# Ordering of the Vector engine's combine step against attention work that shares its storage, in a Strassen-style projection pipeline

A Trainium2 kernel in raw Bass, reviewed for correctness before it was run.

## The reference

~~~python
import math
import jax, jax.numpy as jnp
from jax import lax
import numpy as np
D_MODEL = 2048
BATCH = 1
SEQ = 512
DEPTH = 1
CHUNK = 64
D_MIX = D_MODEL
SB_HEADS = 8
SB_HEAD_DIM = 128
D_SB = SB_HEADS * SB_HEAD_DIM
POOL_WINDOWS = (2, 4, 8, 16)
POOL_GROUPS = len(POOL_WINDOWS)
D_POOL = D_MIX - D_SB
POOL_GROUP = D_POOL // POOL_GROUPS
D_IN = 4 * D_SB + 2 * D_POOL
Q_BLOCK = 128
EPS = 1e-6
kernel_name = "hybrid_stickbreak_pool_block"
def _rmsnorm(x, gain):
    x32 = x.astype(jnp.float32)
    y = x32 * lax.rsqrt(jnp.mean(x32 * x32, axis=-1, keepdims=True) + EPS)
    return (y * gain.astype(jnp.float32)).astype(x.dtype)
def _stick_breaking(q, k, v):
    b, h, s, dh = q.shape
    nb = s // Q_BLOCK
    scale = 1.0 / math.sqrt(dh)
    k_pos = jnp.arange(s, dtype=jnp.int32)
    q_blocks = q.reshape(b, h, nb, Q_BLOCK, dh).transpose(2, 0, 1, 3, 4)
    starts = jnp.arange(nb, dtype=jnp.int32) * Q_BLOCK
    def block(args):
        q_blk, start = args
        q_pos = start + jnp.arange(Q_BLOCK, dtype=jnp.int32)
        z = jnp.einsum('bhqd,bhkd->bhqk', q_blk, k,
                       preferred_element_type=jnp.float32) * scale
        mask = k_pos[None, :] < q_pos[:, None]
        log_keep = jnp.where(mask, jax.nn.log_sigmoid(-z), 0.0)
        log_after = lax.cumsum(log_keep, axis=3, reverse=True) - log_keep
        a = jnp.where(mask, jnp.exp(jax.nn.log_sigmoid(z) + log_after), 0.0)
        return jnp.einsum('bhqk,bhkd->bhqd', a.astype(v.dtype), v)
    out = lax.map(block, (q_blocks, starts))
    return out.transpose(1, 2, 0, 3, 4).reshape(b, h, s, dh)
def _multiscale_pool(u, w_pool, pool_scale):
    b, s, _ = u.shape
    u32 = u.astype(jnp.float32)
    c = jnp.cumsum(u32, axis=1)
    t = jnp.arange(s, dtype=jnp.int32)
    outs = []
    for g, w in enumerate(POOL_WINDOWS):
        sl = slice(g * POOL_GROUP, (g + 1) * POOL_GROUP)
        cg = c[:, :, sl]
        lag = jnp.pad(cg[:, :s - w], ((0, 0), (w, 0), (0, 0)))
        count = jnp.minimum(t + 1, w).astype(jnp.float32)[None, :, None]
        mixed = (cg - lag) / count - u32[:, :, sl]
        outs.append(jnp.einsum('bsc,cd->bsd', mixed, w_pool[g].astype(jnp.float32)))
    y = jnp.concatenate(outs, axis=-1) * pool_scale.astype(jnp.float32)
    return y.astype(u.dtype)
def setup_inputs(seed: int = 0) -> dict:
    key = jax.random.key(seed)
    ks = jax.random.split(key, 8)
    x = jax.random.normal(ks[0], (BATCH, SEQ, D_MODEL), jnp.float32)
    pre_norm_gain = 1.0 + 0.05 * jax.random.normal(ks[1], (DEPTH, D_MODEL), jnp.float32)
    w_in = jax.random.normal(ks[2], (DEPTH, D_MODEL, D_IN), jnp.float32) * D_MODEL ** -0.5
    w_pool = jax.random.normal(ks[3], (DEPTH, POOL_GROUPS, POOL_GROUP, POOL_GROUP), jnp.float32) * POOL_GROUP ** -0.5
    pool_scale = 1.0 + 0.1 * jax.random.normal(ks[4], (DEPTH, D_POOL), jnp.float32)
    w_out = jax.random.normal(ks[5], (DEPTH, D_MIX, D_MODEL), jnp.float32) * D_MIX ** -0.5
    post_norm_gain = 1.0 + 0.05 * jax.random.normal(ks[6], (DEPTH, D_MODEL), jnp.float32)
    return {"x": x, "pre_norm_gain": pre_norm_gain, "w_in": w_in, "w_pool": w_pool,
            "pool_scale": pool_scale, "w_out": w_out, "post_norm_gain": post_norm_gain}
def reference(x, pre_norm_gain, w_in, w_pool, pool_scale, w_out, post_norm_gain):
    b, s, _ = x.shape
    split_at = [D_SB, 2 * D_SB, 3 * D_SB, 4 * D_SB, 4 * D_SB + D_POOL]
    h = x
    for layer in range(DEPTH):
        hn = _rmsnorm(h, pre_norm_gain[layer])
        proj = jnp.einsum('bsd,de->bse', hn, w_in[layer])
        q, k, v, g_a, u_b, g_b = jnp.split(proj, split_at, axis=-1)
        def heads(t):
            return t.reshape(b, s, SB_HEADS, SB_HEAD_DIM).transpose(0, 2, 1, 3)
        y_a = _stick_breaking(heads(q), heads(k), heads(v))
        y_a = y_a.transpose(0, 2, 1, 3).reshape(b, s, D_SB) * jax.nn.silu(g_a)
        y_b = _multiscale_pool(u_b, w_pool[layer], pool_scale[layer]) * jax.nn.silu(g_b)
        mix = jnp.concatenate([y_a, y_b], axis=-1)
        out = jnp.einsum('bse,ed->bsd', mix, w_out[layer])
        h = h + _rmsnorm(out, post_norm_gain[layer])
    return h
_drawn_inputs = setup_inputs
def setup_inputs(seed=0):
    import zlib
    import numpy as np
    out = dict(_drawn_inputs(seed))
    spreads = {}
    factors = {}
    for name, (base, spread) in spreads.items():
        noise = np.random.default_rng([zlib.crc32(name.encode()), seed]).standard_normal(out[name].shape)
        drawn = base * np.exp(spread * noise) if base else spread * noise
        out[name] = __import__('jax').numpy.asarray(drawn.astype(out[name].dtype))
    for name, factor in factors.items():
        out[name] = (out[name] * factor).astype(out[name].dtype)
    return out
~~~

## The kernel before

This version read memory that it had not written, or went out of bounds:

~~~text
RuntimeError: Attempt to read data for sbuf tensor tri_hi (id: 45) accessed memory that's potentially conflicting with
  - k_raw (line 78, 
~~~

Parts that the change does not touch are left out, as marked.

~~~python
from contextlib import ExitStack
import concourse.bass as bass
from concourse import mybir
F32 = mybir.dt.float32
F32R = mybir.dt.float32r
ACT = mybir.ActivationFunctionType
ALU = mybir.AluOpType
AX_X = mybir.AxisListType.X
P = 128
BANK = 512
SEQ = 512
D = 2048
KT = D // P
HEADS = 8
HD = 128
D_SB = HEADS * HD
GROUPS = 4
WINDOWS = (2, 4, 8, 16)
MAX_WINDOW = WINDOWS[-1]
TT = SEQ // P
CHUNK = 2048
KC = CHUNK // BANK
KK = KT // KC
PER_HEAD = 5
HEAD_CHUNKS = PER_HEAD * HEADS
OUT_CHUNKS = (D // BANK) * KK
SCALE = float(HD) ** -0.5
EPS = 1e-6
WIDTH = [SEQ - P * b for b in range(TT)]
START = [0, BANK, 2 * BANK, BANK + WIDTH[1]]
TRI_COLS = sum(WIDTH)
PRODUCTS = 7
A11, R1, S2, S4, S3, A12, A22 = range(PRODUCTS)
HALF = SEQ // 2
KH = KT // 2
OPERAND = KH * HALF
QUARTER = KH * P
UNITS = HEAD_CHUNKS // 2
UNIT_KINDS = PER_HEAD
LAST_UNIT = UNITS - 1
V_STEPS = KT
V_ORDER = [k + half for k in range(KH) for half in (0, KH)]
STEPS = V_STEPS + PRODUCTS * UNITS
RAW_SLOTS = 7
HI_SLOTS = 3
X_SLOTS = 4
ROLE = [[2, 6, 0, 4, 3, 5, 1]]
# ... lines 48 to 50 left out
OUT_KK = (0, 2, 3, 1)
MIX_ORDER = (0, 1, 2, 3, 8, 9, 10, 11, 12, 13, 4, 5, 6, 14, 15, 7)
OUT_HALVES = 2 * OUT_CHUNKS
ROW_HALVES = 2 * TT
OUT_SLOTS = 4
# ... lines 56 to 73 left out
TURN = slot_turns()
def hybrid_layer(nc, xT, x, pre_gain, w_v, w_heads, w_pool, pool_scale, w_out, post_gain, out):
    with ExitStack() as ctx:
        def sb(name, shape, dt=F32, scope=ctx):
            return scope.enter_context(nc.sbuf_tensor(name, shape, dt))
        def sem(name):
            return ctx.enter_context(nc.semaphore(name))
        rstd_dram = nc.dram_tensor("rstd_dram", (SEQ,), F32, kind="Internal").ap()
# ... lines 82 to 150 left out
        ps = ctx.enter_context(nc.psum_tensor("ps", [P, 8 * BANK], F32))
# ... lines 152 to 154 left out
        Y = 3
        ACC = 4
        POOL = 6
        V_BANK = ((ACC, ACC + 1, 2, 0), (1, Y, POOL, POOL + 1))
# ... lines 159 to 213 left out
        weights_ready = sem("weights_ready")
        y_done = sem("y_done")
        y_free = sem("y_free")
        gate_abs = sem("gate_abs")
# ... lines 218 to 242 left out
        POOL_CONSTS = 4
        FINAL_PIECES = 2
# ... lines 245 to 261 left out
        def unit_chunks(u):
            i, r = u // UNIT_KINDS, u % UNIT_KINDS
            h0, h1 = 2 * i, 2 * i + 1
            h = h1 if r >= 3 else h0
# ... lines 266 to 270 left out
        def unit_tiles(u):
            i, r = u // UNIT_KINDS, u % UNIT_KINDS
            h0, h1 = 2 * i, 2 * i + 1
            h = h1 if r >= 3 else h0
# ... lines 275 to 279 left out
        def p0_copy(u):
            return work[:, 0:HALF] if u % UNIT_KINDS == 0 else unit_tiles(u)[0][:, 0:HALF]
        block = ctx.enter_context(nc.Block())
        @block.sync
        def _(sp):
# ... lines 285 to 334 left out
            for u in range(LAST_UNIT):
                i, r = u // UNIT_KINDS, u % UNIT_KINDS
                if r == 3:
                    sp.wait_ge(y_done, 2 * i + 1)
                    load_wp(2 * i)
                for p, freed in ((0, 0), (4, 1), (3, 2), (5, 3)):
                    sp.wait_ge(step_done, step_of(u, freed) + 1)
                    if r == 3 and p == 5:
                        sp.wait_ge(pool_done, 2 * i + 1)
                        load_wp(2 * i + 1)
# ... lines 345 to 372 left out
        def _(act):
# ... lines 374 to 466 left out
            def copy_out(u, p):
                act.wait_ge(step_done, step_of(u, p) + 1)
                src = product_bank(step_of(u, p))
                if p == 0:
                    if u % UNIT_KINDS in (2, 4):
                        act.wait_ge(v_ready, u // UNIT_KINDS * 2 + u % UNIT_KINDS // 2)
                    act.activation(p0_copy(u), src, ACT.Copy).then_inc(copied, 1)
                elif p == 1:
# ... lines 475 to 507 left out
            def v_hi_of(h):
                if h == 0:
                    act.wait_ge(v_drained, 2 * TT)
                else:
                    act.wait_ge(y_done, h)
                act.activation(v_hi[:, :], mix_tile(h), ACT.Copy).then_inc(v_hi_done, 1)
            def gate_softplus(h, which):
                n = 2 * h + which
                u = h // 2 * UNIT_KINDS + (2, 4)[h % 2]
                act.wait_ge(combined, 3 * u + 2 + which)
                if which:
# ... lines 519 to 544 left out
            def o_hi_of(n):
                if n < OUT_SLOTS - 1:
                    act.wait_ge(step_done, step_of(LAST_UNIT, 4 + n) + 1)
                elif n == OUT_SLOTS - 1:
                    act.wait_ge(y_done, HEADS)
                else:
                    act.wait_ge(o_chunk_done, n - OUT_SLOTS + 1)
# ... lines 552 to 556 left out
            for u in range(UNITS):
                i, r = u // UNIT_KINDS, u % UNIT_KINDS
                h0, h1 = 2 * i, 2 * i + 1
                last = u == LAST_UNIT
                for p in range(PRODUCTS):
                    if p in (1, 2, 3):
                        copy_out(u, p - 1)
                    if p == 0 and u > 0:
                        copy_out(u - 1, 6)
                    if step_of(u, p) + 2 < STEPS:
                        w_hi_of(step_of(u, p) + 2)
                    if u == 0 and p < 3:
                        for s in ((2, 3), (0, 1), (2, 3))[p]:
                            v_drain(int(p > 0), s)
# ... lines 571 to 598 left out
                            weights_hi_of(h0)
                        if p == 3:
                            mixed_hi_of(2 * i)
                        if p == 5:
                            v_hi_of(h1)
                        if p == 6:
                            gate_softplus(h0, 0)
                    if r == 3:
                        if p == 1:
                            gate_sigmoid(h0, 0)
                            wp_hi_of(2 * i)
                        if p == 3:
                            gate_softplus(h0, 1)
                        if p == 5:
                            gate_sigmoid(h0, 1)
                            mixed_hi_of(2 * i + 1)
                        if p == 6:
                            k_hi_of(h1, u)
                    if r == 4:
                        if p == 0:
                            q_hi_of(h1, u - 1)
                        if p == 2:
                            softplus_exp(h1)
                        if p == 3:
                            softplus_ln(h1)
                            wp_hi_of(2 * i + 1)
                        if p == 5:
                            softplus_hi_of(h1)
                        if p == 6:
                            gate_softplus(h1, 0)
                    if last:
                        if p == 1:
                            mix_hi_of(0)
                        if p == 4:
                            for k in (1, 2, 3):
                                mix_hi_of(k)
                        if p == 5:
                            o_hi_of(0)
                        if p == 6:
                            o_hi_of(1)
                            for k in (8, 9):
                                mix_hi_of(k)
            h = HEADS - 1
            copy_out(LAST_UNIT, 6)
            gate_sigmoid(h, 0)
            mix_hi_of(10)
            mix_hi_of(11)
            weights_exp_of(h)
            gate_softplus(h, 1)
            weights_hi_of(h)
            gate_sigmoid(h, 1)
            for k in (12, 13, 4, 5, 6):
                mix_hi_of(k)
            o_hi_of(2)
            for k in (14, 15, 7):
                mix_hi_of(k)
            o_hi_of(3)
            def rows_square(s, dc):
                act.wait_ge(rows_done, TT * dc + s + 1)
                act.activation((work if s % 2 else gate_work)[:, :], rows_bank(dc, s), ACT.Square,
                               accum_out=out_ss[:, 4 * s + dc:4 * s + dc + 1]).then_inc(rows_squared, 1)
            for n in range(2, OUT_CHUNKS - KK):
                if n + 2 < OUT_CHUNKS - 1 and n > 1:
                    if n + 2 >= OUT_SLOTS:
                        o_hi_of(n + 2)
                if n == OUT_CHUNKS - KK - 1:
                    o_hi_of(OUT_CHUNKS - 2)
                if n % KK == KK - 1:
                    for s in range(TT):
                        rows_square(s, n // KK)
            o_hi_of(OUT_CHUNKS - 1)
            for s in range(TT):
                rows_square(s, TT - 1)
        @block.vector
        def _(dve):
            dve.memset(neg_half[:, :], -0.5).then_inc(vec_const, 1)
            dve.memset(ones_col[:, :], 1.0).then_inc(vec_const, 1)
            VEC = 2
            def x_lo_of(i):
                k = V_ORDER[i]
                dve.wait_ge(x_hi_done, i + 1)
                dve.scalar_tensor_tensor(x_lo[i % X_SLOTS][:, :], mix_tile(k), pre_gain_col[:, k:k + 1],
                                         x_hi[i % X_SLOTS][:, :].bitcast(F32),
                                         ALU.mult, ALU.subtract).then_inc(x_split, 1)
            def w_lo_of(g):
                dve.wait_ge(w_hi_done, g + 1)
                slot = step_slot(g)
                dve.tensor_tensor(raw_slot(raw_lo, slot), raw_slot(raw, slot), hi_slot(g).bitcast(F32),
                                  ALU.subtract).then_inc(w_split, 1)
            def w_sum(u, p):
                def landed(at):
                    dve.wait_ge(raw_loaded[ROLE[u][at]], TURN[u, at])
                if p == 1:
                    dve.wait_ge(step_done, step_of(u - 1, 4) + 1 if u else 14)
                    landed(0)
                    landed(4)
                    a, b, count = 0, 4, 1
                elif p == 2:
                    dve.wait_ge(step_done, step_of(u - 1, 5) + 1 if u else 15)
                    landed(3)
                    dve.wait_ge(w_summed, 4 * u + 1)
                    a, b = 1, 3
                elif p == 6:
                    dve.wait_ge(step_done, step_of(u - 1, 6) + 1 if u else 16)
                    landed(5)
                    dve.wait_ge(w_summed, 4 * u + 2)
                    a, b = 2, 5
                else:
                    a, b = 4, 3
                dve.tensor_tensor(raw_slot(raw, ROLE[u][p]), raw_slot(raw, ROLE[u][a]),
                                  raw_slot(raw, ROLE[u][b]), ALU.add).then_inc(w_summed, 1)
            def pairs(t, q, half, tok):
                k = half * KH + 2 * q
                return t[:, k * SEQ:(k + 2) * SEQ].rearrange(
                    "p (k t) -> p k t", k=2)[:, :, tok * HALF:(tok + 1) * HALF]
            def operand(t, op, q):
                a = op * OPERAND + 2 * q * HALF
                return t[:, a:a + 2 * HALF]
            def split3(t):
                return t.rearrange("p (k t) -> p k t", k=2)
            def hn_of(q):
                if q == 0:
                    dve.wait_ge(rstd_spread, 16)
                for k in (2 * q, 2 * q + 1, KH + 2 * q, KH + 2 * q + 1):
                    dve.scalar_tensor_tensor(mix_tile(k), mix_tile(k), pre_gain_col[:, k:k + 1],
                                             rstd_rows[:, :], ALU.mult, ALU.mult).then_inc(hn_done, 1)
                dve.wait_ge(hn_done, 4 * (q + 1))
                dve.tensor_tensor(split3(sum1[:, :]), pairs(mix, q, 1, 1), pairs(mix, q, 0, 1),
                                  ALU.subtract).then_inc(a_summed, 1)
            def a_lo_raw(q):
                dve.wait_ge(a_summed, 4 * q + 1)
                dve.scalar_tensor_tensor(split3(sum2[:, :]), split3(sum1[:, :]), -1.0,
                                         pairs(mix, q, 0, 0), ALU.mult,
                                         ALU.subtract).then_inc(a_summed, 1)
                a21 = pairs(mix, q, 0, 1)
                dve.tensor_tensor(a21, pairs(mix, q, 0, 0), a21, ALU.subtract).then_inc(a_summed, 1)
                for n, (op, half, tok) in enumerate(((A11, 0, 0), (A12, 1, 0), (A22, 1, 1))):
                    dve.wait_ge(a_hi_done, PRODUCTS * q + n + 1)
                    dve.tensor_tensor(split3(operand(a_lo, op, q)), pairs(mix, q, half, tok),
                                      split3(operand(a_hi, op, q)).bitcast(F32),
                                      ALU.subtract).then_inc(a_split, 1)
            def a_lo_sums(q):
                dve.wait_ge(a_hi_done, PRODUCTS * q + 4)
                dve.tensor_tensor(operand(a_lo, R1, q), sum1[:, :], operand(a_hi, R1, q).bitcast(F32),
                                  ALU.subtract).then_inc(a_split, 1)
                a12 = pairs(mix, q, 1, 0)
                dve.wait_ge(a_summed, 4 * q + 2)
                dve.scalar_tensor_tensor(a12, a12, -1.0, split3(sum2[:, :]), ALU.mult,
                                         ALU.subtract).then_inc(a_summed, 1)
                dve.wait_ge(a_hi_done, PRODUCTS * q + 5)
                dve.tensor_tensor(operand(a_lo, S2, q), sum2[:, :], operand(a_hi, S2, q).bitcast(F32),
                                  ALU.subtract).then_inc(a_split, 1)
                for n, (op, half, tok) in enumerate(((S3, 0, 1), (S4, 1, 0))):
                    dve.wait_ge(a_hi_done, PRODUCTS * q + 6 + n)
                    dve.tensor_tensor(split3(operand(a_lo, op, q)), pairs(mix, q, half, tok),
                                      split3(operand(a_hi, op, q)).bitcast(F32),
                                      ALU.subtract).then_inc(a_split, 1)
            dve.wait_ge(gain_loaded, 16)
            x_lo_of(0)
            dve.wait_ge(w0_hi_done, 1)
            dve.tensor_tensor(raw_lo[:, 0:BANK], raw[:, 0:BANK], w_hi[:, 0:BANK].bitcast(F32),
                              ALU.subtract).then_inc(w0_split, 1)
            dve.wait_ge(w_hi_done, 1)
            dve.tensor_tensor(raw_lo[:, BANK:2 * BANK], raw[:, BANK:2 * BANK],
                              w_hi[:, BANK:2 * BANK].bitcast(F32), ALU.subtract).then_inc(w_split, 1)
            x_lo_of(1)
            w_lo_of(1)
            x_lo_of(2)
            for i in range(V_STEPS):
                if i + 3 < V_STEPS:
                    x_lo_of(i + 3)
                if i >= V_STEPS - 2:
                    w_sum(0, i - V_STEPS + 3)
                w_lo_of(i + 2)
                if i == 0:
                    dve.wait_ge(pool_const, 1)
                    dve.reciprocal(positions[:, :], positions[:, :]).then_inc(vec_const, 1)
                    dve.wait_ge(vec_const, VEC + 1)
                    for g, w in enumerate(WINDOWS):
                        dve.tensor_scalar(count_fix[:, g * MAX_WINDOW:(g + 1) * MAX_WINDOW],
                                          positions[:, :], float(w), 1.0, ALU.mult,
                                          ALU.max).then_inc(vec_const, 1)
                if i == 3:
                    dve.wait_ge(squared, TT)
                    dve.tensor_scalar(ms_col[:, :], ss_col[:, :], 1.0 / D, EPS, ALU.mult,
                                      ALU.add).then_inc(ms_ready, 1)
                q, part = (i - 4) // 3, (i - 4) % 3
                if i >= 4:
                    if part == 0:
                        hn_of(q)
                    if part == 1:
                        a_lo_raw(q)
                    if part == 2:
                        a_lo_sums(q)
            def combine(u, p):
                n1, n2 = unit_tiles(u)
                dve.wait_ge(step_done, step_of(u, p) + 1)
                src = product_bank(step_of(u, p))
                if p == 3:
                    dve.wait_ge(copied, 4 * u + 3)
                    if u % UNIT_KINDS in (2, 4):
                        dve.wait_ge(u_mixed, u // UNIT_KINDS * 2 + u % UNIT_KINDS // 2)
                    dve.tensor_tensor(n2[:, 0:HALF], p2_neg[:, :], src, ALU.subtract).then_inc(combined, 1)
                elif p == 4:
                    dve.tensor_tensor(n2[:, HALF:SEQ], p1_neg[:, :], src,
                                      ALU.subtract).then_inc(combined, 1)
                else:
                    dve.tensor_tensor(n1[:, 0:HALF], p0_copy(u), src, ALU.add).then_inc(combined, 1)
            def k_lo_of(h):
                dve.wait_ge(qk_hi_done, 2 * h + 1)
                dve.tensor_tensor(k_lo[:, :], k_raw[:, :], k_hi[:, :].bitcast(F32),
                                  ALU.subtract).then_inc(qk_ready, 1)
            def q_lo_of(h):
                dve.wait_ge(qk_hi_done, 2 * h + 2)
                dve.scalar_tensor_tensor(q_lo[:, :], q_raw[:, :], SCALE, q_hi[:, :].bitcast(F32),
                                         ALU.mult, ALU.subtract).then_inc(qk_ready, 1)
            def softplus_of(h):
                dve.wait_ge(z_ln, h + 1)
                dve.scalar_tensor_tensor(tri[:, :], scores, 0.0, tri[:, :],
                                         ALU.max, ALU.add).then_inc(softplus_done, 1)
            def softplus_lo_of(h):
                dve.wait_ge(softplus_hi, h + 1)
                dve.tensor_tensor(tri_lo[:, :], tri[:, :], tri_hi[:, :].bitcast(F32),
                                  ALU.subtract).then_inc(softplus_ready, 1)
            def weights_lo_of(h):
                dve.wait_ge(weights_hi, h + 1)
                dve.tensor_tensor(tri_lo[:, :], tri[:, :], tri_hi[:, :].bitcast(F32),
                                  ALU.subtract).then_inc(weights_ready, 1)
            def v_lo_of(h):
                dve.wait_ge(v_hi_done, h + 1)
                dve.tensor_tensor(v_lo[:, :], mix_tile(h), v_hi[:, :].bitcast(F32),
                                  ALU.subtract).then_inc(v_ready, 1)
            def y_of(h):
                dve.wait_ge(y_done, h + 1)
                dve.wait_ge(gate_done, 2 * h + 2)
                dve.tensor_tensor(mix_tile(h), bank(Y), mix_tile(h), ALU.mult).then_inc(y_free, 1)
            def gate_logsig_of(h, which):
                dve.wait_ge(gate_ln, 2 * h + which + 1)
                src = mix_tile(h if which else HEADS + h)
                dve.scalar_tensor_tensor(gate_work[:, :], src, 0.0, gate_work[:, :],
                                         ALU.min, ALU.subtract).then_inc(gate_logsig, 1)
            def gate_of(h, which):
                dve.wait_ge(gate_sig, 2 * h + which + 1)
                tile = mix_tile(h if which else HEADS + h)
                dve.tensor_tensor(tile, tile, gate_work[:, :], ALU.mult).then_inc(gate_done, 1)
            def u_window_of(z):
                u = z // 2 * UNIT_KINDS + 1
                src = mix_tile(HEADS + z)
                dve.wait_ge(copied, 4 * u + 4)
                dve.wait_ge(combined, 3 * u + 3)
                if z:
                    dve.wait_ge(pool_done, z)
                else:
                    dve.wait_ge(vec_const, VEC + 2 + GROUPS)
                dve.tensor_tensor_scan(cumsum[:, MAX_WINDOW:], ones_col[:, 0:1].to_broadcast([P, SEQ]),
                                       src, 0.0, ALU.mult, ALU.add).then_inc(u_summed, 1)
                lagged = MAX_WINDOW - WINDOWS[z // 2]
                dve.wait_ge(u_summed, z + 1)
                dve.tensor_tensor(work[:, :], cumsum[:, MAX_WINDOW:], cumsum[:, lagged:lagged + SEQ],
                                  ALU.subtract).then_inc(u_window, 1)
            def u_mixed_of(z):
                i = z // 2
                dve.wait_ge(u_window, z + 1)
                dve.tensor_tensor(work[:, 0:MAX_WINDOW], work[:, 0:MAX_WINDOW],
                                  count_fix[:, i * MAX_WINDOW:(i + 1) * MAX_WINDOW],
                                  ALU.mult).then_inc(u_fixed, 1)
                dve.wait_ge(u_fixed, z + 1)
                dve.scalar_tensor_tensor(work[:, :], work[:, :], 1.0 / WINDOWS[i], mix_tile(HEADS + z),
                                         ALU.mult, ALU.subtract).then_inc(u_mixed, 1)
            def mixed_lo_of(z):
                dve.wait_ge(mixed_hi_done, z + 1)
                dve.tensor_tensor(mixed_lo[:, :], work[:, :], mixed_hi[:, :].bitcast(F32),
                                  ALU.subtract).then_inc(mixed_ready, 1)
            def wp_lo_of(z):
                dve.wait_ge(wp_hi_done, z + 1)
                dve.tensor_tensor(wp_lo[:, :], wp_raw[:, :], wp_hi[:, :].bitcast(F32),
                                  ALU.subtract).then_inc(wp_ready, 1)
            def pool_of(i, t):
                rows = mix_tile(HEADS + 2 * i + t)
                if i == 0 and t == 0:
                    dve.wait_ge(scale_loaded, 16)
                dve.wait_ge(pool_done, 2 * i + 2)
                dve.wait_ge(gate_done, 2 * (2 * i + 1) + 1)
                dve.scalar_tensor_tensor(rows, bank(POOL + t), pool_scale_col[:, 2 * i + t:2 * i + t + 1],
                                         rows, ALU.mult, ALU.mult).then_inc(pool_free, 1)
            def mix_lo_of(k):
                dve.wait_ge(mix_hi_done, MIX_ORDER.index(k) + 1)
                dve.tensor_tensor(a_lo[:, k * SEQ:(k + 1) * SEQ], mix_tile(k),
                                  a_hi[:, k * SEQ:(k + 1) * SEQ].bitcast(F32),
                                  ALU.subtract).then_inc(mix_split, 1)
            def o_lo_of(n):
                for b in range(2):
                    j = 2 * n + b
                    cols = slice(b * QUARTER, (b + 1) * QUARTER)
                    dve.wait_ge(o_hi_done, j + 1)
                    dve.tensor_tensor(out_weights(a_lo, o_lo3, n % OUT_SLOTS)[:, cols],
                                      raw_slot(raw, half_slot(j)),
                                      out_weights(a_hi, o_hi3, n % OUT_SLOTS)[:, cols].bitcast(F32),
                                      ALU.subtract).then_inc(o_split, 1)
            for u in range(UNITS):
                i, r = u // UNIT_KINDS, u % UNIT_KINDS
                h0, h1 = 2 * i, 2 * i + 1
                last = u == LAST_UNIT
                for p in range(PRODUCTS):
                    if p in (4, 5, 6):
                        combine(u, p - 1)
                    if p == 0:
                        w_sum(u, 6)
                    if p == 1:
                        w_sum(u, 4)
                    if p in (5, 6) and not last:
                        w_sum(u + 1, p - 4)
                    if u == 0 and p == 1:
                        dve.memset(cumsum[:, 0:MAX_WINDOW], 0.0).then_inc(vec_const, 1)
                    if r == 0:
                        if i > 0:
                            if p == 0:
                                gate_logsig_of(h0 - 1, 0)
                            if p == 2:
                                gate_of(h0 - 1, 0)
                            if p == 3:
                                weights_lo_of(h0 - 1)
                            if p == 4:
                                gate_logsig_of(h0 - 1, 1)
                                pool_of(i - 1, 0)
                    if r == 1:
                        if p == 0:
                            k_lo_of(h0)
                            q_lo_of(h0)
                        if p == 2 and i > 0:
                            gate_of(h0 - 1, 1)
                            y_of(h0 - 1)
                        if p == 3:
                            v_lo_of(h0)
                            if i > 0:
                                pool_of(i - 1, 1)
                        if p == 4:
                            softplus_of(h0)
                        if p == 6:
                            softplus_lo_of(h0)
                    if r == 2:
                        if p == 1:
                            u_window_of(2 * i)
                        if p == 2:
                            u_mixed_of(2 * i)
                        if p == 3:
                            weights_lo_of(h0)
                        if p == 4:
                            mixed_lo_of(2 * i)
                    if r == 3:
                        if p == 0:
                            gate_logsig_of(h0, 0)
                        if p == 1:
                            wp_lo_of(2 * i)
                        if p == 2:
                            gate_of(h0, 0)
                        if p == 3:
                            u_window_of(2 * i + 1)
                        if p == 4:
                            gate_logsig_of(h0, 1)
                            u_mixed_of(2 * i + 1)
                        if p == 5:
                            v_lo_of(h1)
                    if r == 4:
                        if p == 0:
                            k_lo_of(h1)
                            q_lo_of(h1)
                        if p == 2:
                            gate_of(h0, 1)
                            y_of(h0)
                            mixed_lo_of(2 * i + 1)
                        if p == 3:
                            wp_lo_of(2 * i + 1)
                        if p == 4:
                            softplus_of(h1)
                        if p == 6:
                            softplus_lo_of(h1)
                    if step_of(u, p) + 2 < STEPS:
                        w_lo_of(step_of(u, p) + 2)
                    if last:
                        if p == 3:
                            mix_lo_of(0)
                        if p == 5:
                            o_lo_of(0)
                            mix_lo_of(1)
                            mix_lo_of(2)
                        if p == 6:
                            mix_lo_of(3)
            h = HEADS - 1
            gate_logsig_of(h, 0)
            o_lo_of(1)
            for k in (8, 9, 10, 11):
                mix_lo_of(k)
            gate_of(h, 0)
            gate_logsig_of(h, 1)
            weights_lo_of(h)
            pool_of(GROUPS - 1, 0)
            pool_of(GROUPS - 1, 1)
            gate_of(h, 1)
            for k in (12, 13, 4, 5, 6):
                mix_lo_of(k)
# ... lines 1000 to 1074 left out
        def _(pe):
# ... lines 1076 to 1081 left out
            def values_step(i):
# ... lines 1083 to 1106 left out
                for s in range(TT):
                    for g in range(2):
                        mm = three(bank(V_BANK[g][s]), both((xh, xl), s * P, (s + 1) * P),
                                   both((hi, lo), g * BANK, (g + 1) * BANK), False, i == V_STEPS - 1)
                        if i == V_STEPS - 1 and (s, g) != (TT - 1, 1):
                            mm.then_inc(v_rows_done, 1)
                mm.then_inc(step_done, 1)
            for i in range(V_STEPS):
                values_step(i)
            def product(u, p):
                g = step_of(u, p)
                pe.wait_ge(w_split, g + 1)
                if u == 0:
                    pe.wait_ge(a_split, PRODUCTS * 3 + (1, 4, 5, 7, 7, 7, 7)[p])
                    if p < 2:
                        pe.wait_ge(v_drained, p + 1)
                if p == 0 and u:
                    pe.wait_ge(combined, 3 * u)
                if p == 1 and u:
                    pe.wait_ge(copied, 4 * u)
                if p in (2, 3, 4):
# ... lines 1128 to 1132 left out
                for k in range(KH):
                    a = p * OPERAND + k * HALF
                    mm = three(dst, both((hi, lo), k * P, (k + 1) * P), both((a_hi, a_lo), a, a + HALF),
                               k == 0 and p in (0, 1, 5), k == KH - 1)
                mm.then_inc(step_done, 1)
            def tri_part(b, skip=0):
# ... lines 1139 to 1162 left out
            def weighted_values(h):
# ... lines 1164 to 1167 left out
                for b in range(TT):
                    a, z = tri_part(b)
                    mm = three(bank(Y)[:, b * P:], both((v_hi, v_lo), b * P, (b + 1) * P),
                               both((tri_hi, tri_lo), a, z), b == 0, b == TT - 1)
                mm.then_inc(y_done, 1)
            def pool_tiles(z):
                pe.wait_ge(mixed_ready, z + 1)
                pe.wait_ge(wp_ready, z + 1)
                if z % 2 == 0 and z:
                    pe.wait_ge(pool_free, z)
                for t in range(2):
# ... lines 1179 to 1181 left out
            for u in range(UNITS):
                i, r = u // UNIT_KINDS, u % UNIT_KINDS
                h0, h1 = 2 * i, 2 * i + 1
                for p in range(PRODUCTS):
                    product(u, p)
                    if r == 0 and i > 0:
                        if p == 0:
                            suffix_sums(h0 - 1)
                        if p == 3:
                            weighted_values(h0 - 1)
                    if r == 1 and p == 1:
                        qk(h0)
                    if r == 2:
                        if p == 0:
                            suffix_sums(h0)
                        if p == 3:
                            weighted_values(h0)
                    if r == 3 and p == 2:
                        pool_tiles(2 * i)
                    if r == 4:
# ... lines 1202 to 1206 left out
            def rows_tile(dc, s, c):
# ... lines 1208 to 1210 left out
                for k in range(KC):
                    a = (OUT_KK[c] * KC + k) * SEQ + s * P
                    mm = three(rows_bank(dc, s), both(acts, a, a + P),
                               both((hi, lo), k * BANK, (k + 1) * BANK),
                               c == 0 and k == 0, c == KK - 1 and k == KC - 1)
                return mm
            def mix_needed(c):
# ... lines 1218 to 1235 left out
            for n in range(2, OUT_CHUNKS - KK):
# ... lines 1237 to 1240 left out
                for s in range(TT):
                    if c == 0 and dc == 1 and s == Y:
                        pe.wait_ge(y_free, HEADS)
                    if c == 0 and dc == 2:
                        pe.wait_ge(rows_free, s + 1)
                    mm = rows_tile(dc, s, c)
                    if c == KK - 1 and s < TT - 1:
                        mm.then_inc(rows_done, 1)
                mm.then_inc(o_chunk_done, 1)
# ... lines 1250 to 1256 left out
def kernel(x, pre_norm_gain, w_in, w_pool, pool_scale, w_out, post_norm_gain):
# ... lines 1258 to 1282 left out
    args = {name: nc.dram_tensor(name, a.shape, F32, kind="ExternalInput").ap()
            for name, a in arrays.items()}
    out = nc.dram_tensor("out", (TT, P, D), F32, kind="ExternalOutput").ap()
# ... lines 1286 to 1289 left out
~~~

## The change

The projection into k, q, gate and pool tiles is done in 20 units of seven Strassen-Winograd products each. The Vector and Scalar engines combine the products into k, q, gate and pool tiles while the previous head's attention is still finishing on the Tensor engine. The raw k tile shares storage with `tri_hi`, the rounded triangular attention weights. The change makes the first combine of every pair-opening unit after the first wait until the previous head's weighted value sum is complete, so k is written only once those weights have been consumed.

~~~diff
--- before.py
+++ after.py
@@ -795,8 +795,10 @@
                 dve.wait_ge(step_done, step_of(u, p) + 1)
                 src = product_bank(step_of(u, p))
                 if p == 3:
                     dve.wait_ge(copied, 4 * u + 3)
+                    if u % UNIT_KINDS == 0 and u:
+                        dve.wait_ge(y_done, u // UNIT_KINDS * 2)
                     if u % UNIT_KINDS in (2, 4):
                         dve.wait_ge(u_mixed, u // UNIT_KINDS * 2 + u % UNIT_KINDS // 2)
                     dve.tensor_tensor(n2[:, 0:HALF], p2_neg[:, :], src, ALU.subtract).then_inc(combined, 1)
                 elif p == 4:
~~~

## The check

The check is the build for the chip, then a run in the instruction-level simulator with its race detector on. The run must end, and the outputs must be finite and agree with the reference within bounds. The ways it can end:

A. it passes
B. a data race: two accesses to the same memory (SBUF, PSUM or DRAM) that nothing orders, a PSUM bank conflict among them
C. a semaphore race: a wait that different increments can meet, or an increment or clear that is not ordered with a wait and can change what the wait sees
D. deadlock or hang: instructions wait on each other for ever, whether the build finds the cycle, the simulator stops, or the run times out
E. NaN or inf turns up in an output or on the way
F. wrong values: finite, but they differ from the reference by more than the check allows
G. a read of memory that was never written or still holds another tile's data, or an access out of bounds
H. the build refuses the kernel: no space, an operand or instruction that the hardware rules do not allow, or a check of the builder such as low-precision accumulation
I. the chip stops the program with an error

## The review, before the run

**`k_raw` over `tri_hi` (the reported failure).** The error says that a read of `tri_hi` met bytes belonging to `k_raw`. `k_hi_of(h1, u)` runs at r=3, p=6, when only the second output tile is complete, so `k_raw` is evidently `n2` for r=0 and r=3.

At r=0 the Tensor engine runs `product(u, 3)` and then `weighted_values(h0 - 1)`, which reads `tri_hi`. The old `combine(u, 3)` waited only for `step_done` of product 3 and `copied`. Both can be met before the weighted sum runs, so `n2[:, 0:HALF]` could be overwritten first.

The new wait is `y_done >= u // UNIT_KINDS * 2`. `weighted_values` increments `y_done` once per head, and head 2i-1 brings it to 2i. For u = 5, 10, 15 the waits are 2, 4, 6, which are exact. u = 0 is excluded because no head precedes it.

**Other writes to the raw tiles at r=0.**
- `combine(u, 4)` and `combine(u, 5)` wait for products 4 and 5, which follow the weighted sum on the Tensor engine. The Trainium skill's PSUM page says matmuls start and complete in program order, so `step_done` covers it.
- `copy_out(u, 6)` is later still.
- `copy_out(u, 0)`, the early one, goes to `work` through `p0_copy`.

Only `combine(u, 3)` was open.

**r=3.** `weighted_values(h0)` runs at r=2, p=3, before every product of r=3. The early copy into `n1` waits for product 0 of that unit. No added wait is needed.

**Reverse direction.** `k_lo_of` and `q_lo_of` read the raw tiles at p=0 of r=1 and r=4. `tri_hi` is next written by `softplus_hi_of`, whose input comes from `softplus_of` at p=4 on the same Vector queue. `weights_lo_of(h0 - 1)` reads `tri_hi` at r=0, p=3, one slot before the combine.

**Deadlock.** `weighted_values(h0 - 1)` needs the following, all issued before `combine(u, 3)`:
- `weights_lo_of(h0 - 1)`, Vector slot p=3; the combine is in slot p=4.
- `v_lo_of(h1)`, at r=3, p=5 of the previous pair.
- `y_of` of the preceding head, at r=4, p=2.
- `product(u, 3)`, whose weight split was issued at p=1.

`weights_hi_of` on the Scalar engine cannot need anything behind the combine, because `weights_lo_of` already preceded it in Vector order. Products 4 onward may have to wait for the combine, but they follow the weighted sum, so no cycle closes.

**PSUM.** The start flags (`p in (0, 1, 5)`) and the combine formulas imply that products 1, 3 and 5 share one accumulator and 0, 2, 4 and 6 the other. A later `combine(u, 3)` leaves the first occupied longer, so product 5 must wait on `combined`. That guard is probably in the omitted lines. It would have been needed before too; this change only lengthens the interval.

**`work`.** At r=0 it holds product 0. Its last earlier Vector reader is `mixed_lo_of(2i+1)` at r=4, p=2. `product(u, 0)` waits for `combined >= 3u`, which the Vector engine raises after that read. `u_window_of` overwrites it only at r=2, after `combine(u, 5)`.

**Counts.** No increment is added or moved: `combined` stays 3 per unit, `copied` 4, and `y_done` ends at 8. Only the Tensor engine raises `y_done`, so no other increment can meet the wait.

**Shapes and numerics.** Operands and arithmetic are unchanged. No tile is added.

**Least trust.** The overlay declarations and the hidden Tensor waits deserve it. The old run stopped early, so another shared-storage conflict after u=5, or in the output projection, may not have been seen. The visible tail guard, `act.wait_ge(y_done, HEADS)` before the fourth output slot, suggests reuse was considered there.

A 0.75, B 0.09, C 0.02, D 0.03, E 0.01, F 0.03, G 0.06, H 0.01, I 0.00.

Forecast: A.

## The result

The version failed with a data race.

~~~text
RaceCondition: Single-core race (core 0)
WRITE(gate_work) without proper synchronization with prior op WRITE(gate_work) which is Activation instruction #475, but this WRITE is only synchronized with Activation instructions through #470.
Prior Instruction I-1578 : ACT Activation wait:S[rows_done]>=1 out=[dt.float32@gate_work_set:[[512, 128], [1, 512]], dt.float32@out_ss_set:[[16, 128], [1, 1]]] in=[dt.float32@ps_set+2048:[[4096, 128], [1, 512]], 0, 1, 0] func=ActivationFunctionType.Square  update:S[rows_squared]++1
Current Instruction I-1582 : ACT Activation wait:S[rows_done]>=3 out=[dt.float32@gate_work_set:[[512, 128], [1, 512]], dt.float32@out_ss_set+8:[[16, 128], [1, 1]]] in=[dt.float32@ps_set+3072:[[4096, 128], [1, 512]], 0, 1, 0] func=ActivationFunctionType.Square  update:S[rows_squared]++1
~~~

## The repair

A later version passed the same check. Against the failing version:

~~~diff
--- before.py
+++ after.py
@@ -648,19 +648,27 @@
             weights_hi_of(h)
             gate_sigmoid(h, 1)
             for k in (12, 13, 4, 5, 6):
                 mix_hi_of(k)
             o_hi_of(2)
             for k in (14, 15, 7):
                 mix_hi_of(k)
             o_hi_of(3)
             def rows_square(s, dc):
-                act.wait_ge(rows_done, TT * dc + s + 1)
+                n = TT * dc + s
+                if dc == 3:
+                    act.wait_ge(rows_done, 3 * 3 + s + 1)
+                elif s == TT - 1:
+                    act.wait_ge(o_chunk_done, KK * (dc + 1))
+                else:
+                    act.wait_ge(rows_done, 3 * dc + s + 1)
+                if n >= 2:
+                    act.wait_ge(rows_squared, n - 1)
                 act.activation((work if s % 2 else gate_work)[:, :], rows_bank(dc, s), ACT.Square,
                                accum_out=out_ss[:, 4 * s + dc:4 * s + dc + 1]).then_inc(rows_squared, 1)
             for n in range(2, OUT_CHUNKS - KK):
                 if n + 2 < OUT_CHUNKS - 1 and n > 1:
                     if n + 2 >= OUT_SLOTS:
                         o_hi_of(n + 2)
                 if n == OUT_CHUNKS - KK - 1:
                     o_hi_of(OUT_CHUNKS - 2)
                 if n % KK == KK - 1:
~~~

## Why

**The fault.** It lies in `rows_square`, which the change does not touch. Each call writes a full squared tile into one of two scratch tiles, `(work if s % 2 else gate_work)[:, :]`. The useful result goes to one column of `out_ss`. The only wait in the call is `act.wait_ge(rows_done, TT * dc + s + 1)`, which concerns the Tensor engine's matmuls. Nothing makes the call wait for the earlier square that wrote the same scratch tile.

**The message, by arithmetic.** The prior instruction waits for `rows_done` >= 1, which `TT * dc + s + 1` gives only for s=0, dc=0. The current one waits for >= 3, which is s=2, dc=0. Its accumulator is `out_ss` + 8, and `4 * s + dc` is 8. Both s values are even, so both write `gate_work`.

The wait on `rows_done` carries over only the Activation instructions that the matmuls depended on. The message puts that limit at #470, and the first square is #475. This fits if `o_hi_of` issues two activations per call, as the two `o_hi_done` counts per chunk in `o_lo_of` suggest. `o_hi_of(4)` and `o_hi_of(5)`, run at n=2 and n=3, would then be #471 to #474. The last matmuls of chunk 3 would need Activation work only through `o_hi_of(3)`. The body of `o_hi_of` is not fully printed, so this numbering is an inference; the missing order is not.

**Why it appeared now.** The earlier version has the same tail but stopped on the `tri_hi`/`k_raw` conflict. With the added `y_done` wait, the run reported this later place instead.

**What removes it.** The lines `if n >= 2:` and `act.wait_ge(rows_squared, n - 1)` do. With n = `TT * dc + s`, square n waits until squares 0 to n-2 have completed. That includes square n-2, the previous square to write the same scratch tile. For the reported pair n is 2, so the wait is `rows_squared` >= 1. It orders the two writes by a completion count, so it is a real cure. It also keeps two squares in flight.

**What has nothing to do with it.** The new `rows_done` and `o_chunk_done` waits do not touch the reported pair: for s=2, dc=0 the threshold is 3 before and after. They mend a second fault.

In the printed loop the Tensor engine raises `rows_done` only under `if c == KK - 1 and s < TT - 1`, which is three times per dc. The fourth row tile is signalled by `o_chunk_done`. The old wait for s=3, dc=0 was `rows_done` >= 4, and that fourth increment comes only from chunk 7. On the Scalar engine `rows_square(3, 0)` stands at n=3, ahead of `o_hi_of(6)` at n=4 and `o_hi_of(7)` at n=5. Chunks 6 and 7 need those weights. The Scalar engine would therefore wait for the Tensor engine, and the Tensor engine for the Scalar engine.

That hang is not run, because the race at s=2 comes first. It also assumes that the omitted Tensor lines wait for the split weights and raise `rows_done` nowhere else for dc=0. The repair's thresholds (`3 * dc + s + 1`, then 10 to 13 for dc=3) agree with three increments for each of dc 0 to 2 and four for dc 3.

No run shows either half of the repair alone.

## On a chip

No harm from the reported race itself is shown: the squared tiles are scratch that no printed line reads afterwards, the `out_ss` columns of the two squares differ, and the Trainium skill's page "PSUM — Partial Sum Buffer" calls the ScalarE queue strict FIFO. This rests on that page and the printed code, since the Vector engine's tail is partly omitted. The wait counts in the same function would, by the printed code, hang a chip as well, on the same assumptions about the omitted Tensor lines (not run).

## The review in hindsight

The review closed the conflict that had been reported and traced the accesses around it, but it did not trace the squares in the Scalar engine's tail. Its step "No increment is added or moved" compares the two versions and is right; the counts it goes on to name are `combined`, `copied` and `y_done`, not `rows_done`. The `work` paragraph follows that tile only through the units, and `gate_work` is never traced.

Under "Least trust" the review said that a conflict "in the output projection, may not have been seen". It then took comfort from `act.wait_ge(y_done, HEADS)` and gave A 0.75. The old run had stopped before the tail, so that run did not vouch for it.

The tail of the Scalar engine was printed. `(work if s % 2 else gate_work)` shows two scratch tiles for the four squares of each `dc`, and no printed Scalar line waits on `rows_squared`. Elsewhere the kernel waits on its own engine's results, as in `dve.wait_ge(u_summed, z + 1)`. Setting `TT * dc + s + 1` against `s < TT - 1` would have exposed the count fault too.

The analysis of the added `y_done` wait found no fault in it, and the run reported none there.

## What to carry to other kernels

When a change repairs a failure that stopped a run early, everything that would have run after that point is untested by that run and must be traced as new code. Where an instruction's main output is only scratch, count the scratch tiles against the calls: under this check the second write to a tile by the Scalar or Vector engine needs a wait or an explicit drain that implies the completion of the first, even on the same engine. Derive each wait threshold from the lines that raise the semaphore, including conditions that skip an increment.
